# Transformer forward pass with differential attention, Fourier mixing, gMLP and relative-bias attention

A Trainium2 kernel in raw Bass, and a series of changes to it. Each change is traced through the code, then its result is given.

The kernel runs 256 tokens of width 1024 through a list of phases, and every engine except Pool walks the same sequence of beats with `walk`, partly unrolled and partly in `Fori` loops. The sync queue streams weight blocks into `RAW` slots, and VectorE forms `LO` as `RAW` minus `HI`. PE multiplies into the PSUM banks `G`, `U`, `M`, `R` and `ACC`, and ScalarE and VectorE evacuate them. VectorE and Pool build the relative-position bias `B1` during the first feed-forward phase, three heads on VectorE and one in a Pool loop, and Pool also raises the norm statistics to the power -0.5 and applies the gain and bias of the gMLP layer norm. Named semaphores, counted from zero over the whole run, order every handover between engines, and also dependent steps on one engine; Pool's bias loop uses drains for that.

## The inputs

The reference program's inputs, by name, type and shape:

~~~text
x: float32 [1, 256, 1024]
positions: int32 [1, 256]
rel_bias: float32 [32, 4]
ffn1_norm: float32 [1, 1024]
ffn1_wg: float32 [1, 1024, 2816]
ffn1_wu: float32 [1, 1024, 2816]
ffn1_wd: float32 [1, 2816, 1024]
mix_norm: float32 [1, 1024]
w_in: float32 [1, 1024, 4096]
lambda_q1: float32 [1, 64]
lambda_k1: float32 [1, 64]
lambda_q2: float32 [1, 64]
lambda_k2: float32 [1, 64]
subln_g: float32 [1, 128]
w_fourier_out: float32 [1, 512, 1024]
w_attn_out: float32 [1, 512, 1024]
w_out: float32 [1, 1024, 1024]
ffn2_norm: float32 [1, 1024]
ffn2_wg: float32 [1, 1024, 2816]
ffn2_wu: float32 [1, 1024, 2816]
ffn2_wd: float32 [1, 2816, 1024]
final_norm: float32 [1024]
a_norm_g_2: float32 [1, 1024]
a_w_in_2: float32 [1, 1024, 6144]
a_ln_g_2: float32 [1, 2048]
a_ln_b_2: float32 [1, 2048]
a_w_s_2: float32 [1, 16, 128, 128]
a_b_s_2: float32 [1, 16, 128]
a_w_out_2: float32 [1, 2048, 1024]
kv_norm_g_2: float32 [1024]
w_kv_2: float32 [1024, 2048]
b_norm_g_2: float32 [1, 1024]
b_w_qz_2: float32 [1, 1024, 2048]
b_rel_bias_2: float32 [1, 16, 513]
b_w_out_2: float32 [1, 1024, 1024]
final_norm_g_2: float32 [1024]
~~~

## The kernel

This version passes the check below. Parts that the changes do not touch are left out, as marked.

~~~python
from contextlib import ExitStack
import numpy as np
import concourse.bass as bass
from concourse import mybir
from concourse.alu_op_type import AluOpType as ALU
P = 128
TOK = 256
NT = TOK // P
D = 1024
KD = D // P
BC = 256
FF = 2816
HEADS1, VDIM1, DH = 4, 128, 64
HEADS2 = 16
AW = 2048
CHUNK = 64
NREL2 = 513
LAMBDA_INIT = 0.2
NEG = -1e30
N_FROM = [1, 2, 3, 4, 5, 6, 7, 8, 12, 16, 23, 32, 46, 64, 91]
BUCKETS = list(range(15, -1, -1)) + list(range(17, 32))
STEPS = [1 - n for n in N_FROM[::-1]] + N_FROM
NSTEP = len(STEPS)
class Phase:
    def __init__(self, name, expands, contract, n, norm=None):
        self.name, self.expands, self.contract, self.n = name, expands, contract, n
        self.kinds = expands + ([contract] if contract else [])
        self.slot = dict(self.kinds)
# ... lines 29 to 37 left out
PHASES = [
# ... lines 39 to 46 left out
NSLOT = 5
BEATS = [b for ph in PHASES for b in ph.beats()]
PH = {ph.name: ph for ph in PHASES}
DMAS = {"yab": 2}
# ... lines 51 to 57 left out
    if _ph.contract:
        _expanded += _ph.n
SEMS = """x_in const_in gain bias_pos ident zeros
 res ssq var rsqrt half xn xt_ps xt_hi xt_lo out_done
 silu act_b h hh hl bias_tmp0
 m2_ta m2_tb
 lam lam_act bias_prep bias_dve bias_mask bias_tmp bias_acc bias_stage
 m_q m_k m_v m_uf m_s m_add m_max m_neg m_exp m_rcp m_c2 m_t2 m_attn m_pT_ps m_pT m_pv m_on m_sq m_ssq m_onn m_oT m_oT_hi m_oT_lo
 m_t1_ps m_t1a m_t1b m_ft_ps m_ft_hi m_ft_lo
 a_v a_sum a_mu a_sq a_var a_par a_ws a_wt_ps a_wt a_vn a_vg a_vs a_mix a_mx a_zu
 b_hb b_mask b_k b_q b_v b_s b_add b_max b_neg b_exp b_rcp b_pT_ps b_pTa b_pTb b_pv b_oz b_ozz b_ozT b_sz
""".split()
def build(nc, T, out):
    f32, f32r, i32 = mybir.dt.float32, mybir.dt.float32r, mybir.dt.int32
    ACT, AX = mybir.ActivationFunctionType, mybir.AxisListType
    ctx = ExitStack()
    with ctx:
        KB = 1024
        cursor = [-(-nc.sbuf_base // 64) * 64]
        def at(name, cols, dt, offset):
            return nc.alloc_sbuf_tensor_at(name, [P, cols], dt, offset=offset)
        def region(size):
            cursor[0] += -(-size // 32) * 32
            assert cursor[0] <= nc.sbuf_usable_end
            return cursor[0] - -(-size // 32) * 32
        def sb(name, cols, dt=f32):
            return at(name, cols, dt, region(4 * cols))
        RAW = [sb(f"raw{s}", KD * BC) for s in range(4)]
        HI = [sb(f"hi{s}", KD * BC, f32r) for s in range(4)]
        LO = [sb(f"lo{s}", KD * BC, f32r) for s in range(4)]
        X = sb("residual", NT * D)
        XN = sb("xn", NT * D)
        XT = [sb("xT_hi", KD * TOK, f32r), sb("xT_lo", KD * TOK, f32r)]
        GAIN = [sb("gain0", D), sb("gain1", D)]
        SA, SB, H = sb("stage_a", 512), sb("stage_b", 512), sb("h", 512)
        HH, HL = sb("h_hi", 512, f32r), sb("h_lo", 512, f32r)
        IDENT = sb("ident", P)
        ZERO = at("zero", P, mybir.dt.bfloat16, region(2 * P))
        ST = sb("stats", 112)
        HALF = sb("minus_half", 4)
        r0 = region(16 * KB)
        XK = [at("xTk_hi", KD * TOK, f32r, r0), at("xTk_lo", KD * TOK, f32r, r0 + 8 * KB)]
        FT = [at("fourierT_hi", 4 * TOK, f32r, r0), at("fourierT_lo", 4 * TOK, f32r, r0 + 4 * KB)]
        OT = [at("attnT_hi", 4 * TOK, f32r, r0 + 8 * KB), at("attnT_lo", 4 * TOK, f32r, r0 + 12 * KB)]
        VG = at("v_gelu", NT * AW, f32, r0)
# ... lines 103 to 106 left out
        UF = at("ufT", 512, f32, a0 + 16 * KB)
        CC = at("dft_ch", 256, f32, a0 + 18 * KB)
        CS = at("dft_tok", NT * 2 * TOK, f32, a0 + 19 * KB)
        PT1 = [at("attnT_a", 512, f32, a0 + 23 * KB), at("attnT_b", 512, f32, a0 + 25 * KB)]
        SUBG = at("subln", VDIM1, f32, a0 + 27 * KB)
        LQ = at("lambda_in", 4 * DH, f32, a0 + 27 * KB + 512)
        REL = at("rel", NT * TOK, f32, a0 + 29 * KB)
        BTMP = at("bias_step", 4 * 512, f32, a0 + 31 * KB)
        STAB = at("step_table", NSTEP * 5, f32, a0 + 39 * KB)
        SSTG = at("step_now", 5, f32, a0 + 39 * KB + 640)
        RBI = at("rel_bias", 32 * HEADS1, f32, a0 + 39 * KB + 704)
        POS = at("positions", 3 * TOK + 8, i32, a0 + 40 * KB + 256)
        APAR = at("ln_slices", 3 * BC, f32, a0)
        WS = at("ws", 2 * P, f32, a0 + 3 * KB)
        WT = at("wsT", 2 * P, f32, a0 + 4 * KB)
        VN = at("v_norm", 512, f32, a0 + 5 * KB)
        VL = at("v_ln", 512, f32, a0 + 7 * KB)
        MX = at("mixed", 512, f32, a0 + 9 * KB)
        HB = at("bias2", HEADS2 * TOK, f32, a0)
        PTB = at("probsT1", 4 * 2 * P, f32, a0 + 16 * KB)
# ... lines 127 to 129 left out
        G, U, M, R = [ctx.enter_context(nc.psum_tensor(n, [P, 512], f32)) for n in ("pG", "pU", "pM", "pR")]
        ACC = [ctx.enter_context(nc.psum_tensor(f"pAcc{i}", [P, 512], f32)) for i in range(4)]
        XBANK = [G, U, M, R]
        VSUM = ST[:, 96:112]
        sem = {n: ctx.enter_context(nc.semaphore("s_" + n)) for n in SEMS}
        full = [ctx.enter_context(nc.semaphore(f"s_full{s}")) for s in range(NSLOT)]
        s_hi = [ctx.enter_context(nc.semaphore(f"s_hi{s}")) for s in range(NSLOT)]
        s_lo = [ctx.enter_context(nc.semaphore(f"s_lo{s}")) for s in range(NSLOT)]
        used = [ctx.enter_context(nc.semaphore(f"s_used{s}")) for s in range(NSLOT)]
        s_par = [ctx.enter_context(nc.semaphore(f"s_par{n}")) for n in range(3)]
        def wait(e, name, n):
            if not isinstance(n, int) or n > 0:
                e.wait_ge(sem[name], n)
        def inc(ins, name, n=1):
            return ins.then_inc(sem[name], n)
        def wait_used(e, ph, kind, i):
            s = ph.slot[kind]
            e.wait_ge(used[s], ph.uses0[s] + i + 1)
        def v3(ap, a):
            return ap.rearrange("p (a c) -> p a c", a=a)
        def fbc(ap, n):
            return ap.unsqueeze(2).broadcast_to([ap.shape[0], ap.shape[1], n])
        def walk(e, first, before, after, ahead, lead, tail_loop):
            for b in BEATS[:min(lead, 2)]:
                ahead(e, *b)
            pos = 0
            first(e, PHASES[0])
            if lead:
                ahead(e, *BEATS[2])
            for np_, ph in enumerate(PHASES):
                flat = ph.beats()
                end_pos = pos + len(flat)
                def straight(lst):
                    nonlocal pos
                    for b in lst:
                        before(e, *b)
                        after(e, *b)
                        if pos == end_pos - 1 and np_ + 1 < len(PHASES):
                            first(e, PHASES[np_ + 1])
                        if pos + lead < len(BEATS):
                            ahead(e, *BEATS[pos + lead])
                        pos += 1
                ne = len(ph.expands)
                if ph.contract and ph.n > 3:
                    straight(flat[:ne])
                    end = ph.n - tail_loop
                    body = len(ph.kinds)
                    def spot(k, i):
                        kind = ph.kinds[k % body][0]
                        i = i + k // body
                        return (ph, kind, i - 1) if k % body == ne else (ph, kind, i)
                    with e.Fori(1, end) as i:
                        for k in range(body):
                            before(e, *spot(k, i))
                            after(e, *spot(k, i))
                            if lead:
                                ahead(e, *spot(k + lead, i))
                    pos += body * (end - 1)
                    straight(flat[ne + body * (end - 1):])
                else:
                    straight(flat)
        def nothing(*_):
            pass
        def cols_of(w, j, k=KD):
            return w.rearrange("(k p) c -> p k c", p=P)[:, :, bass.ts(j, BC)]
        def rows_of(w, j):
            return w.rearrange("(n r p) c -> p n r c", r=2, p=P)[:, j, :, :]
        w_in, a_in, w_kv, w_qz = T["w_in"][0], T["a_w_in_2"][0], T["w_kv_2"], T["b_w_qz_2"][0]
        SOURCE = {
# ... lines 199 to 224 left out
        GAINS = ["ffn1_norm", "mix_norm", "ffn2_norm", "final_norm", "a_norm_g_2", "kv_norm_g_2", "b_norm_g_2",
                 "final_norm_g_2"]
        def load_gain(sp, n):
            w = T[GAINS[n]]
            w = w if len(w.shape) == 1 else w[0]
            wait(sp, "xn", 2 * (n - 1))
            inc(sp.dma_start(GAIN[n % 2][:, :], w.partition_broadcast(P)), "gain", 16)
        def load_block(sp, ph, kind, i):
# ... lines 233 to 241 left out
            if kind == "yab":
                sp.dma_start(dst[:, 0:4, :], cols_of(T["w_fourier_out"][0], i, 4)).then_inc(full[s], 16)
                sp.dma_start(dst[:, 4:8, :], cols_of(T["w_attn_out"][0], i, 4)).then_inc(full[s], 16)
            else:
                sp.dma_start(dst, SOURCE[ph.name, kind](i)).then_inc(full[s], 16)
        def load_mix_params(pool, i):
            for n, w in enumerate((T["a_ln_g_2"][0], T["a_ln_b_2"][0], T["a_b_s_2"][0].rearrange("h t -> (h t)"))):
                pool.dma_start(APAR[:, n * BC:(n + 1) * BC],
                               w[bass.ts(i, BC)].partition_broadcast(P)).then_inc(s_par[n], 16)
            ws = T["a_w_s_2"][0].rearrange("(n h) t s -> t n h s", h=2)
            inc(pool.dma_start(v3(WS[:, :], 2), ws[:, i, :, :]), "a_ws", 16)
# ... lines 253 to 259 left out
        def split_lo(dve, ph, kind, i):
            s = ph.slot[kind]
            dve.wait_ge(s_hi[s], ph.uses0[s] + i + 1)
            dve.tensor_tensor(LO[s][:, :], RAW[s][:, :], HI[s][:, :].bitcast(f32),
                              ALU.subtract).then_inc(s_lo[s], 1)
        def ready(pe, ph, kind, i):
            s = ph.slot[kind]
            pe.wait_ge(s_lo[s], ph.uses0[s] + i + 1)
            return s
# ... lines 269 to 301 left out
        def open_acc(pe, ph):
            for b in ACC:
                pe.matmul(b[:, :], ZERO[:, :], ZERO[:, 0:1].broadcast_to([P, 512]), start=True, stop=False,
                          skip_group_check=True)
        NORMT = {"ffn1": [0], "mixin": [1], "ffn2": [2], "vgate": [3], "chunk": [4, 5]}
        def pe_first(pe, ph):
            for q in NORMT.get(ph.name, []):
                for t in range(NT):
                    g = q if q < 3 else q + 1
                    wait(pe, "xn", 2 * g + t + 1)
                    for half in range(2):
# ... lines 313 to 315 left out
                        for k in range(4):
                            last = pe.transpose(XBANK[b][:, k * P:(k + 1) * P],
                                                XN[:, t * D + (4 * half + k) * P:t * D + (4 * half + k + 1) * P],
                                                IDENT[:, :])
                        inc(last, "xt_ps")
            if ph.name == "gmlp":
                wait(pe, "a_v", 16)
            if ph.contract and ph.name != "gates":
                open_acc(pe, ph)
        def mm32(pe, o, a, b, start=True, stop=True):
            return pe.matmul(o, a, b, start=start, stop=stop)
        def m_scores(pe, j):
            wait(pe, "m_q", j + 1)
            wait(pe, "m_k", j + 1)
            wait(pe, "m_pT", 2 * j)
            for h in range(2):
                for s in range(2):
                    r = slice(s * DH, (s + 1) * DH)
                    for qt in range(NT):
                        last = mm32(pe, ACC[2 * h + s][:, qt * TOK:(qt + 1) * TOK],
                                    QT1[r, h * TOK + qt * P:h * TOK + (qt + 1) * P], KT1[r, h * TOK:(h + 1) * TOK])
                    inc(last, "m_s")
        def m_dft1(pe, j):
            wait(pe, "m_uf", j + 1)
            wait(pe, "const_in", 16 * 7)
            wait(pe, "m_v", j + 1)
            for t, bank in enumerate((M, R)):
                for g in range(2):
                    last = mm32(pe, bank[:, g * 256:(g + 1) * 256],
                                UF[:, g * TOK + t * P:g * TOK + (t + 1) * P], CC[:, :])
            inc(last, "m_t1_ps")
        def m_dft2(pe, j):
# ... lines 348 to 365 left out
        PVB, OTB = (U, ACC[2]), (G, ACC[3])
# ... lines 367 to 384 left out
        def b_scores(pe, i):
# ... lines 386 to 395 left out
            for bank, heads in ((G, (0, 2)), (U, (1, 3))):
# ... lines 397 to 401 left out
                inc(last, "b_s")
            wait(pe, "b_s", 4 * i + 1)
            tile0((1, 3))
        def b_pT(pe, i):
# ... lines 406 to 415 left out
        def b_pv(pe, i):
# ... lines 417 to 425 left out
            inc(last, "b_pv")
        def b_ozT(pe, i):
            wait(pe, "b_ozz", i + 1)
            for r in range(2):
                for qt in range(NT):
                    last = pe.transpose(R[:, r * TOK + qt * P:r * TOK + (qt + 1) * P],
                                        H[:, qt * BC + r * P:qt * BC + (r + 1) * P], IDENT[:, :])
            inc(last, "b_ozT")
# ... lines 434 to 545 left out
        def norm_act(act, g, add_res):
            for t in range(NT):
                if add_res is not None:
                    wait(act, "res", 4 * add_res + 2 * t + 2)
                elif g == 0:
                    wait(act, "x_in", 16)
                inc(act.activation(XN[:, t * D:(t + 1) * D], X[:, t * D:(t + 1) * D], ACT.Square,
                                   accum_out=ST[:, 4 * g + t:4 * g + t + 1]), "ssq")
        SSQ0 = {0: 0, 1: 2, 2: 4, 3: 6, 4: 8, 5: 10, 7: 12}
        RSQRT = {("norm", g, t): (32 + 2 * g + t, 1) for g in (0, 1) for t in range(NT)}
# ... lines 556 to 559 left out
        RS_ORDER = list(RSQRT)
        def rsqrt(dve, what, ssq, scale, eps):
            c, w = RSQRT[what]
            k = RS_ORDER.index(what)
            inc(dve.tensor_scalar(ST[:, c:c + w], ssq, scale, eps, ALU.mult, ALU.add), "var")
            wait(dve, "rsqrt", k + 1)
        def rsqrt_pool(pool, *whats):
            for what in whats:
                c, w = RSQRT[what]
                wait(pool, "var", RS_ORDER.index(what) + 1)
                inc(pool.tensor_tensor(ST[:, c:c + w], ST[:, c:c + w], HALF[:, 0:w], ALU.pow), "rsqrt")
        def norm_dve(dve, g, to=None, reuse=False, eps=1e-6):
            dst = XN if to is None else to
            for t in range(NT):
                r = ST[:, 32 + 2 * g + t:32 + 2 * g + t + 1]
                if reuse:
                    r = ST[:, 32 + 2 * (g - 1) + t:32 + 2 * (g - 1) + t + 1]
                    wait(dve, "xt_ps", 4 * 4 + 2 * t + 2)
                else:
                    wait(dve, "ssq", SSQ0[g] + t + 1)
                    rsqrt(dve, ("norm", g, t), ST[:, 4 * g + t:4 * g + t + 1], 1.0 / D, eps)
                wait(dve, "gain", 16 * (g + 1))
                sl = slice(t * D, (t + 1) * D)
                inc(dve.scalar_tensor_tensor(out=dst[:, sl], in0=X[:, sl], scalar=r, in1=GAIN[g % 2][:, :],
                                             op0=ALU.mult, op1=ALU.mult), "xn")
        def residual_dve(dve, r, ph, scale):
            wait_used(dve, ph, ph.contract[0], ph.n - 1)
            for t in range(NT):
                for n in range(2):
                    sl = slice(t * D + n * 512, t * D + (n + 1) * 512)
                    inc(dve.scalar_tensor_tensor(out=X[:, sl], in0=ACC[2 * t + n][:, :], scalar=scale,
                                                 in1=X[:, sl], op0=ALU.mult, op1=ALU.add), "res")
        def xt_dst(x, b):
            t, half = b // 2, b % 2
            return v3(x[:, :], KD)[:, 4 * half:4 * half + 4, t * P:(t + 1) * P]
        def split_x_act(act, q, x):
            for b in range(4):
                wait(act, "xt_ps", 4 * q + b + 1)
                inc(act.activation(xt_dst(x[0], b), v3(XBANK[b][:, :], 4), ACT.Copy), "xt_hi")
        def split_x_dve(dve, q, x):
            for b in range(4):
                wait(dve, "xt_hi", 4 * q + b + 1)
                inc(dve.tensor_tensor(xt_dst(x[1], b), v3(XBANK[b][:, :], 4),
                                      xt_dst(x[0], b).bitcast(f32), ALU.subtract), "xt_lo")
# ... lines 604 to 626 left out
        def bias_prepare(dve):
            wait(dve, "bias_pos", 64)
            kh, kl = POS[:, TOK:2 * TOK], POS[:, 2 * TOK:3 * TOK]
            q0 = 3 * TOK
            inc(dve.tensor_scalar(kh, POS[:, 0:TOK], 12, None, ALU.arith_shift_right), "bias_tmp0")
            inc(dve.tensor_scalar(kl, POS[:, 0:TOK], 4095, None, ALU.bitwise_and), "bias_tmp0")
            inc(dve.tensor_scalar(POS[:, q0 + 2:q0 + 4], POS[:, q0:q0 + 2], 12, None, ALU.arith_shift_right), "bias_tmp0")
            inc(dve.tensor_scalar(POS[:, q0 + 4:q0 + 6], POS[:, q0:q0 + 2], 4095, None, ALU.bitwise_and), "bias_tmp0")
            wait(dve, "bias_tmp0", 4)
            QF = ST[:, 96:100]
            inc(dve.tensor_copy(QF, POS[:, q0 + 2:q0 + 6]), "bias_tmp0")
            wait(dve, "bias_tmp0", 5)
            for t in range(NT):
                inc(dve.tensor_scalar(BTMP[:, t * TOK:(t + 1) * TOK], kh, ST[:, 96 + t:97 + t], 4096.0,
                                      ALU.subtract, ALU.mult), "bias_tmp0")
            wait(dve, "bias_tmp0", 7)
            for t in range(NT):
                inc(dve.scalar_tensor_tensor(out=REL[:, t * TOK:(t + 1) * TOK], in0=kl, scalar=ST[:, 98 + t:99 + t],
                                             in1=BTMP[:, t * TOK:(t + 1) * TOK], op0=ALU.subtract, op1=ALU.add),
                    "bias_tmp0")
            rises = STAB[:, 0:4 * NSTEP]
            h4 = HEADS1
            n = len(N_FROM)
            for s in range(n):
                hi_b, lo_b = BUCKETS[s + 1], BUCKETS[s]
                inc(dve.tensor_tensor(rises[:, s * h4:(s + 1) * h4], RBI[:, hi_b * h4:(hi_b + 1) * h4],
                                      RBI[:, lo_b * h4:(lo_b + 1) * h4], ALU.subtract), "bias_tmp0")
            inc(dve.tensor_tensor(rises[:, n * h4:(n + 1) * h4], RBI[:, 17 * h4:18 * h4], RBI[:, 0:h4], ALU.subtract),
                "bias_tmp0")
            inc(dve.tensor_tensor(rises[:, (n + 1) * h4:NSTEP * h4], RBI[:, 18 * h4:32 * h4],
                                  RBI[:, 17 * h4:31 * h4], ALU.subtract), "bias_tmp0")
            wait(dve, "bias_tmp0", 9 + n + 2)
            inc(dve.tensor_copy(ST[:, 100:101], ST[:, 96:97]), "bias_prep", 2)
        POOL_HEAD = HEADS1 - 1
        def bias_start(dve):
            for h in range(POOL_HEAD):
                c = BUCKETS[0] * HEADS1 + h
                inc(dve.tensor_scalar(B1[:, :].rearrange("p (t h k) -> p t h k", t=NT, h=HEADS1)[:, :, h, :],
                                      v3(REL[:, :], NT), 0.0, RBI[:, c:c + 1], ALU.mult, ALU.add), "bias_dve")
        def bias_step(dve, s):
            mask = BTMP[:, 512:1024]
            wait(dve, "bias_dve", 3 * s + 3)
            inc(dve.tensor_scalar(mask, REL[:, :], STAB[:, bass.ds(4 * NSTEP + s, 1)], None, ALU.is_ge), "bias_mask")
            wait(dve, "bias_mask", s + 1)
            for h in range(POOL_HEAD):
                acc = B1[:, :].rearrange("p (t h k) -> p t h k", t=NT, h=HEADS1)[:, :, h, :]
                inc(dve.scalar_tensor_tensor(out=acc, in0=v3(mask, NT), scalar=STAB[:, bass.ds(4 * s + h, 1)],
                                             in1=acc, op0=ALU.mult, op1=ALU.add), "bias_dve")
        def dve_first(dve, ph):
            n = ph.name
            if n == "ffn1":
                norm_dve(dve, 0)
                split_x_dve(dve, 0, XT)
                bias_prepare(dve)
                bias_start(dve)
            elif n == "mixin":
                residual_dve(dve, 0, PH["ffn1"], 0.5)
                norm_dve(dve, 1)
                split_x_dve(dve, 1, XT)
                lambda_dve(dve)
            elif n == "ffn2":
                residual_dve(dve, 1, PH["gates"], 1.0)
                norm_dve(dve, 2)
                split_x_dve(dve, 2, XT)
            elif n == "vgate":
                residual_dve(dve, 2, PH["ffn2"], 0.5)
                norm_dve(dve, 3, to=X)
                norm_dve(dve, 4)
                split_x_dve(dve, 3, XT)
            elif n == "chunk":
                residual_dve(dve, 3, PH["gmlp"], 1.0)
                norm_dve(dve, 5)
                split_x_dve(dve, 4, XK)
                norm_dve(dve, 6, reuse=True)
                split_x_dve(dve, 5, XT)
        LAM = 64
        def lambda_dve(dve):
            wait(dve, "const_in", 16 * 7)
            for n in range(2):
                a = LQ[:, 2 * n * DH:(2 * n + 1) * DH]
                inc(dve.tensor_tensor(a, a, LQ[:, (2 * n + 1) * DH:(2 * n + 2) * DH], ALU.mult), "lam")
            wait(dve, "lam", 2)
            for n in range(2):
                inc(dve.tensor_reduce(ST[:, LAM + n:LAM + n + 1], LQ[:, 2 * n * DH:(2 * n + 1) * DH], AX.X, ALU.add),
                    "lam")
            wait(dve, "lam_act", 1)
            inc(dve.tensor_tensor(ST[:, LAM + 4:LAM + 5], ST[:, LAM + 3:LAM + 4], ST[:, LAM + 2:LAM + 3],
                                  ALU.subtract), "lam")
            wait(dve, "lam", 5)
            inc(dve.tensor_scalar(ST[:, LAM + 5:LAM + 6], ST[:, LAM + 4:LAM + 5], -LAMBDA_INIT, None, ALU.add), "lam")
            inc(dve.tensor_scalar(SUBG[:, :], SUBG[:, :], 1.0 - LAMBDA_INIT, None, ALU.mult), "lam")
        def lambda_act(act):
            wait(act, "lam", 4)
            inc(act.activation(ST[:, LAM + 2:LAM + 4], ST[:, LAM:LAM + 2], ACT.Exp), "lam_act")
        def h_hi(act, ph, i):
            if not isinstance(i, int) or i:
                wait_used(act, ph, ph.contract[0], i - 1)
            wait(act, "h", ph.exp0 + i + 1)
            inc(act.activation(HH[:, :], H[:, :], ACT.Copy), "hh")
        def h_lo(dve, ph, i):
            wait(dve, "hh", ph.exp0 + i + 1)
            inc(dve.tensor_tensor(HL[:, :], H[:, :], HH[:, :].bitcast(f32), ALU.subtract), "hl")
# ... lines 729 to 735 left out
        def act_before(act, ph, kind, i):
            pass
        def act_after(act, ph, kind, i):
# ... lines 739 to 750 left out
            elif n == "mixin":
                if kind == "q":
                    wait_used(act, ph, kind, i)
                    wait(act, "m_s", 4 * i)
                    inc(act.activation(QT1[:, :], G[:, :], ACT.Copy, scale=DH ** -0.5), "m_q")
                    if i == 1:
# ... lines 757 to 790 left out
            elif n == "vgate":
# ... lines 792 to 797 left out
                if c == 7:
                    wait(act, "a_mu", 2)
                    for t in range(NT):
                        if t:
                            wait(act, "a_sq", t)
                        inc(act.activation(XN[:, :], VG[:, t * AW:(t + 1) * AW], ACT.Square,
                                           bias=ST[:, 70 + t:71 + t], accum_out=ST[:, 72 + t:73 + t]), "a_sq")
            elif n == "gmlp":
                if kind == "z":
# ... lines 807 to 809 left out
                elif kind == "u":
                    wait_used(act, ph, kind, i)
                    wait(act, "h", ph.exp0 + i)
                    inc(act.activation(SB[:, :], U[:, :], ACT.Gelu_apprx_tanh), "act_b")
                    if is0:
                        h_hi(act, ph, 0)
                elif not last:
                    h_hi(act, ph, i + 1)
            else:
                if kind == "k":
                    wait_used(act, ph, kind, i)
                    wait(act, "b_s", 4 * i)
                    if is0:
                        wait(act, "h", ph.exp0)
                    inc(act.activation(SB[:, :], G[:, :], ACT.Copy), "b_k")
                elif kind == "q":
                    wait_used(act, ph, kind, i)
                    inc(act.activation(GAIN[0][:, 0:512], U[:, :], ACT.Copy, scale=DH ** -0.5), "b_q")
                    if not is0:
                        h_hi_chunk(act, ph, i - 1)
                elif kind == "v":
                    wait_used(act, ph, kind, i)
                    wait(act, "b_pv", i)
                    inc(act.activation(XN[:, 1536:2048], M[:, :], ACT.Copy), "b_v")
                    for c in range(8):
                        h = c % 4
                        o = XN[:, h * TOK:(h + 1) * TOK] if c < 4 else XN[:, D + h * P:D + (h + 1) * P]
                        if c % 4 == 0:
                            wait(act, "b_neg", 2 * i + c // 4 + 1)
# ... lines 839 to 851 left out
        def m_pT_act(act, j):
            wait(act, "m_pv", j)
            wait(act, "m_pT_ps", 2 * j + 1)
            inc(act.activation(PT1[0][:, :], ACC[0][:, :], ACT.Copy), "m_pT")
            wait(act, "m_pT_ps", 2 * j + 2)
            inc(act.activation(PT1[1][:, :], ACC[1][:, :], ACT.Copy), "m_pT")
        def ft_act(act, j):
            wait(act, "m_ft_ps", j + 1)
            inc(act.activation(FT[0][:, 2 * j * TOK:2 * (j + 1) * TOK], R[:, :], ACT.Copy), "m_ft_hi")
        def oT_act(act, j):
            wait(act, "m_oT", j + 1)
            inc(act.activation(OT[0][:, 2 * j * TOK:2 * (j + 1) * TOK], OTB[j][:, :], ACT.Copy), "m_oT_hi")
# ... lines 864 to 868 left out
        def h_hi_chunk(act, ph, i):
            wait(act, "b_ozT", i + 1)
            if not isinstance(i, int) or i:
                wait_used(act, ph, "bout", i - 1)
            inc(act.activation(HH[:, :], R[:, :], ACT.Copy), "hh")
        def m_softmax_dve(dve, j):
            if j:
                wait(dve, "m_pT_ps", 2 * j)
            wait(dve, "bias_acc", 1 + NSTEP)
            wait(dve, "bias_dve", 3 + 3 * NSTEP)
            for h in range(2):
                rows = v3(XN[:, h * D:(h + 1) * D], 4)
                for st in range(2):
                    wait(dve, "m_s", 4 * j + 2 * h + st + 1)
                    bias = B1[:, :].rearrange("p (t h k) -> p t h k", t=NT, h=HEADS1)[:, :, 2 * j + h, :]
                    inc(dve.tensor_tensor(rows[:, st::2, :], v3(ACC[2 * h + st][:, :], NT), bias, ALU.add), "m_add")
                wait(dve, "m_add", 4 * j + 2 * h + 2)
                mx = ST[:, 80 + 4 * h:84 + 4 * h]
                inc(dve.tensor_reduce(mx, rows, AX.X, ALU.max), "m_max")
                wait(dve, "m_max", 2 * j + h + 1)
                inc(dve.tensor_scalar(mx, mx, -1.0, None, ALU.mult), "m_neg")
        def m_attn_dve(dve, j):
            wait(dve, "m_exp", 8 * j + 8)
            inc(dve.reciprocal(ST[:, 88:96], ST[:, 88:96]), "m_rcp")
            wait(dve, "m_rcp", j + 1)
            wait(dve, "lam", 7)
            for b in range(4):
                c = ST[:, 89 + 2 * b:90 + 2 * b]
                inc(dve.tensor_tensor(c, c, ST[:, LAM + 5:LAM + 6], ALU.mult), "m_c2")
            for b in range(4):
                e1, e2 = XN[:, b * 512:b * 512 + TOK], XN[:, b * 512 + TOK:(b + 1) * 512]
                wait(dve, "m_c2", 4 * j + b + 1)
                inc(dve.tensor_scalar(e2, e2, ST[:, 89 + 2 * b:90 + 2 * b], None, ALU.mult), "m_t2")
                wait(dve, "m_t2", 4 * j + b + 1)
                inc(dve.scalar_tensor_tensor(out=e1, in0=e1, scalar=ST[:, 88 + 2 * b:89 + 2 * b], in1=e2,
                                             op0=ALU.mult, op1=ALU.add), "m_attn")
        def ft_dve(dve, j):
            sl = slice(2 * j * TOK, 2 * (j + 1) * TOK)
            wait(dve, "m_ft_hi", j + 1)
            inc(dve.tensor_tensor(FT[1][:, sl], R[:, :], FT[0][:, sl].bitcast(f32), ALU.subtract), "m_ft_lo")
# ... lines 909 to 925 left out
        def oT_dve(dve, j):
            sl = slice(2 * j * TOK, 2 * (j + 1) * TOK)
            wait(dve, "m_oT_hi", j + 1)
            inc(dve.tensor_tensor(OT[1][:, sl], OTB[j][:, :], OT[0][:, sl].bitcast(f32), ALU.subtract), "m_oT_lo")
        def dve_before(dve, ph, kind, i):
            if ph.name == "gmlp" and kind == "z":
                wait(dve, "a_wt_ps", i + 1)
                wait(dve, "a_mix", i)
                r3, w3 = v3(R[:, 0:2 * P], 2), v3(WT[:, :], 2)
                inc(dve.tensor_copy(w3[0:CHUNK, :, :], r3[0:CHUNK, :, :]), "a_wt")
                inc(dve.tensor_copy(w3[CHUNK:P, :, CHUNK:P], r3[CHUNK:P, :, CHUNK:P]), "a_wt")
                wait(dve, "a_vg", i)
                for t in range(NT):
                    inc(dve.tensor_scalar(VN[:, t * BC:(t + 1) * BC],
                                          v3(VG[:, :], NT)[:, t, bass.ts(i, BC)], ST[:, 70 + t:71 + t],
                                          ST[:, 72 + t:73 + t], ALU.add, ALU.mult), "a_vn")
        def b_after_v(dve, i):
            wait(dve, "b_pT_ps", 3 * i)
            hb = HB[:, bass.ts(i, 4 * TOK)].rearrange("p (h k) -> p h k", h=4)
            for n, bank in enumerate((G, U)):
                wait(dve, "b_s", 4 * i + n + 2)
                inc(dve.tensor_tensor(v3(XN[:, 0:D], 4)[:, n::2, ::-1], v3(bank[:, :], 2)[:, :, ::-1],
                                      hb[:, n::2, :], ALU.add), "b_add")
            wait(dve, "b_add", 3 * i + 2)
            inc(dve.tensor_reduce(ST[:, 80:84], v3(XN[:, 0:D], 4), AX.X, ALU.max), "b_max")
            wait(dve, "b_max", 2 * i + 1)
            inc(dve.tensor_scalar(ST[:, 80:84], ST[:, 80:84], -1.0, None, ALU.mult), "b_neg")
            wait(dve, "b_s", 4 * i + 4)
            inc(dve.tensor_tensor(v3(XN[:, D:1536], 4)[:, :, ::-1], v3(R[:, :], 4)[:, :, ::-1], hb[:, :, 0:P],
                                  ALU.add), "b_add")
            wait(dve, "b_add", 3 * i + 3)
            inc(dve.tensor_reduce(ST[:, 84:88], v3(XN[:, D:1536], 4), AX.X, ALU.max), "b_max")
            wait(dve, "b_max", 2 * i + 2)
            inc(dve.tensor_scalar(ST[:, 84:88], ST[:, 84:88], -1.0, None, ALU.mult), "b_neg")
        def b_oz_dve(dve, i):
            wait(dve, "b_pv", i + 1)
            for t in range(NT):
                inv = ST[:, 92 - 4 * t:96 - 4 * t]
                inc(dve.tensor_tensor(v3(H[:, t * BC:(t + 1) * BC], 4), v3(R[:, t * BC:(t + 1) * BC], 4),
                                      fbc(inv, DH), ALU.mult), "b_oz")
            wait(dve, "b_oz", 2 * (i + 1))
            wait(dve, "b_sz", i + 1)
            inc(dve.tensor_tensor(H[:, :], H[:, :], SA[:, :], ALU.mult), "b_ozz")
        def b_hl_dve(dve, ph, i):
            wait(dve, "hh", ph.exp0 + i + 1)
            inc(dve.tensor_tensor(HL[:, :], R[:, :], HH[:, :].bitcast(f32), ALU.subtract), "hl")
        def b_pT_dve(dve, i):
            wait(dve, "b_pT_ps", 3 * i + 3)
            inc(dve.tensor_copy(GAIN[0][:, 512:1024], R[:, :]), "b_pTb")
        def dve_after(dve, ph, kind, i):
            n = ph.name
            is0 = isinstance(i, int) and i == 0
            last = isinstance(i, int) and i == ph.n - 1
            if n == "ffn1":
                s = (0 if kind == "gate" else 1) if is0 and kind != "down" else \
                    3 * i - 1 + (kind == "up") if kind != "down" else 3 * i + 4
                if not isinstance(s, int) or s < NSTEP:
                    bias_step(dve, s)
            if n in ("ffn1", "ffn2"):
                if kind == "up":
                    wait_used(dve, ph, kind, i)
                    wait(dve, "silu", ph.exp0 + i + 1)
                    wait(dve, "hl", ph.exp0 + i)
                    inc(dve.tensor_tensor(H[:, :], U[:, :], SA[:, :], ALU.mult), "h")
                    if is0:
                        h_lo(dve, ph, 0)
                elif kind == "down" and not last:
                    h_lo(dve, ph, i + 1)
            elif n == "mixin":
# ... lines 995 to 1045 left out
            elif n == "gmlp":
                if kind == "z":
                    wait(dve, "a_mix", i + 1)
                    wait(dve, "h", ph.exp0 + i)
                    dve.wait_ge(s_par[2], 16 * (i + 1))
# ... lines 1051 to 1068 left out
            else:
# ... lines 1070 to 1073 left out
                elif kind == "v":
# ... lines 1075 to 1080 left out
                    inc(dve.reciprocal(ST[:, 88:96], ST[:, 88:96]), "b_rcp")
                elif kind == "z" and is0:
                    b_pT_dve(dve, 0)
                elif kind == "bout":
                    if not last:
                        b_pT_dve(dve, i + 1)
                    if isinstance(i, int) and i == ph.n - 2:
                        b_oz_dve(dve, ph.n - 1)
                        b_hl_dve(dve, ph, ph.n - 1)
        block = ctx.enter_context(nc.Block())
        @block.sync
        def _(sp):
            inc(sp.dma_start(v3(X[:, :], NT), T["x"][0].rearrange("(t p) d -> p t d", p=P)), "x_in", 16)
            load_gain(sp, 0)
            def sp_first(e, ph):
                if ph.name == "ffn1":
                    load_gain(e, 1)
                elif ph.name == "gates":
                    load_gain(e, 2)
                elif ph.name == "ffn2":
                    load_gain(e, 3)
                elif ph.name == "vgate":
                    load_gain(e, 4)
                elif ph.name == "gmlp":
                    load_gain(e, 5)
                    load_gain(e, 6)
            walk(sp, sp_first, nothing, nothing, load_block, 3, 1)
            load_gain(sp, 7)
            for t in range(NT):
                wait(sp, "xn", 2 * 7 + t + 1)
                inc(sp.dma_start(out[0].rearrange("(t p) d -> t p d", p=P)[t], XN[:, t * D:(t + 1) * D]),
                    "out_done", 16)
            wait(sp, "out_done", 32)
        @block.gpsimd
        def _(pool):
            inc(pool.memset(IDENT[:, :], 0.0), "ident")
            inc(pool.memset(HALF[:, :], -0.5), "half")
            inc(pool.memset(ZERO[:, :], 0.0), "zeros")
            wait(pool, "ident", 1)
            inc(pool.affine_select(out=IDENT[:, :], in_=IDENT[:, :], compare_op=ALU.not_equal, fill=1.0, base=0,
                                   pattern=[[-1, P]], channel_multiplier=1), "ident")
            wait(pool, "half", 1)
            rsqrt_pool(pool, ("norm", 0, 0), ("norm", 0, 1))
            wait(pool, "bias_prep", 2)
            acc = B1[:, :].rearrange("p (t h k) -> p t h k", t=NT, h=HEADS1)[:, :, POOL_HEAD, :]
            c = BUCKETS[0] * HEADS1 + POOL_HEAD
            inc(pool.tensor_scalar(acc, v3(REL[:, :], NT), 0.0, RBI[:, c:c + 1], ALU.mult, ALU.add), "bias_acc")
            with pool.Fori(0, NSTEP) as j:
                pool.drain()
                inc(pool.tensor_copy(SSTG[:, 0:1], STAB[:, bass.ds(4 * j + POOL_HEAD, 1)]), "bias_stage")
                inc(pool.tensor_copy(SSTG[:, 4:5], STAB[:, bass.ds(4 * NSTEP + j, 1)]), "bias_stage")
                pool.drain()
                inc(pool.tensor_scalar(BTMP[:, 0:512], REL[:, :], SSTG[:, 4:5], SSTG[:, 0:1], ALU.is_ge, ALU.mult),
                    "bias_tmp")
                pool.drain()
                inc(pool.tensor_tensor(acc, acc, v3(BTMP[:, 0:512], NT), ALU.add), "bias_acc")
            rsqrt_pool(pool, *RS_ORDER[2:RS_ORDER.index(("ln",)) - 2])
            wait(pool, "res", 12)
            load_mix_params(pool, 0)
            rsqrt_pool(pool, *RS_ORDER[RS_ORDER.index(("ln",)) - 2:RS_ORDER.index(("ln",)) + 1])
            def layer_norm_affine(i):
                wait(pool, "a_vn", 2 * i + 2)
                pool.wait_ge(s_par[0], 16 * (i + 1))
                pool.wait_ge(s_par[1], 16 * (i + 1))
                g = APAR[:, 0:BC].unsqueeze(1).broadcast_to([P, NT, BC])
                b = APAR[:, BC:2 * BC].unsqueeze(1).broadcast_to([P, NT, BC])
                inc(pool.tensor_tensor(v3(VL[:, :], NT), v3(VN[:, :], NT), g, ALU.mult), "a_vg")
                wait(pool, "a_vg", i + 1)
                inc(pool.tensor_tensor(v3(VL[:, :], NT), v3(VL[:, :], NT), b, ALU.add), "a_vs")
            with pool.Fori(0, PH["gmlp"].n - 1) as i:
                layer_norm_affine(i)
                wait(pool, "a_mx", i + 1)
                wait(pool, "a_wt_ps", i + 1)
                load_mix_params(pool, i + 1)
            layer_norm_affine(PH["gmlp"].n - 1)
            wait(pool, "res", 16)
            src = bass.AP(T["b_rel_bias_2"].tensor, P + 1, [[1, P], [NREL2, HEADS2], [1, TOK]])
            inc(pool.dma_start(v3(HB[:, :], HEADS2), src), "b_hb", 16)
            rsqrt_pool(pool, *RS_ORDER[-4:])
        @block.scalar
        def _(act):
            small = [(POS[:, 0:TOK], T["positions"][0].partition_broadcast(P)),
                     (POS[:, 3 * TOK:3 * TOK + NT], T["positions"][0].rearrange("(t p) -> p t", p=P)),
                     (RBI[:, :], T["rel_bias"].rearrange("b h -> (b h)").partition_broadcast(P)),
                     (STAB[:, 4 * NSTEP:5 * NSTEP], T["steps"].partition_broadcast(P)),
                     (LQ[:, 0:DH], T["lambda_q1"][0].partition_broadcast(P)),
                     (LQ[:, DH:2 * DH], T["lambda_k1"][0].partition_broadcast(P)),
                     (LQ[:, 2 * DH:3 * DH], T["lambda_q2"][0].partition_broadcast(P)),
                     (LQ[:, 3 * DH:4 * DH], T["lambda_k2"][0].partition_broadcast(P)),
                     (SUBG[:, :], T["subln_g"][0].partition_broadcast(P)),
                     (CC[:, :], T["dft_ch"]),
                     (CS[:, :].rearrange("p (t c k) -> p t c k", t=NT, c=2), T["dft_tok"])]
            small = [(d, a, "bias_pos" if n < 4 else "const_in") for n, (d, a) in enumerate(small)]
            for dst, src, name in small:
                inc(act.dma_start(dst, src, allow_slow_non_contiguous=True), name, 16)
            walk(act, act_first, act_before, act_after, split_hi, 3, 1)
            norm_act(act, 7, 4)
        @block.vector
        def _(dve):
            walk(dve, dve_first, dve_before, dve_after, split_lo, 3, 1)
            residual_dve(dve, 4, PH["chunk"], 1.0)
            norm_dve(dve, 7)
        @block.tensor
        def _(pe):
            wait(pe, "ident", 2)
            wait(pe, "zeros", 1)
            walk(pe, pe_first, pe_before, pe_after, nothing, 0, 0)
def kernel(**inputs):
# ... lines 1189 to 1193 left out
    ang_t = 2 * np.pi * (np.outer(tk, tk) % TOK) / TOK
    arrays["dft_ch"] = (np.concatenate([np.cos(ang_c), np.sin(ang_c)], 1) / np.sqrt(P * TOK)).astype(np.float32)
    dft = np.stack([np.cos(ang_t), -np.sin(ang_t)]).reshape(2, NT, P, TOK)
    arrays["dft_tok"] = np.ascontiguousarray(dft.transpose(2, 1, 0, 3)).astype(np.float32)
    arrays["steps"] = np.array(STEPS, np.float32)
    nc = bacc.Bacc("TRN2", target_bir_lowering=False, num_devices=1)
    T = {name: nc.dram_tensor("in_" + name, a.shape, mybir.dt.from_np(a.dtype), kind="ExternalInput").ap()
         for name, a in arrays.items()}
    out = nc.dram_tensor("out", (1, TOK, D), mybir.dt.float32, kind="ExternalOutput").ap()
# ... lines 1203 to 1206 left out
~~~

## The check

Each version is built for the chip and then run in the instruction-level simulator with its race detector on. The run must end, and the outputs must be finite and agree with the reference within bounds. A version can fail by a data race (a PSUM bank conflict among them), a semaphore race, a deadlock, NaN or inf, wrong values, a read of memory that it has not written, or a refusal by the build. The simulator fills memory that was never written with NaN and refuses most reads of bytes that still belong to an earlier tile.

## Change 1, to the kernel above

~~~diff
--- before.py
+++ after.py
@@ -61,7 +61,7 @@
  res ssq var rsqrt half xn xt_ps xt_hi xt_lo out_done
  silu act_b h hh hl bias_tmp0
  m2_ta m2_tb
- lam lam_act bias_prep bias_dve bias_mask bias_tmp bias_acc bias_stage
+ lam lam_act bias_prep bias_tmp bias_acc bias_stage
  m_q m_k m_v m_uf m_s m_add m_max m_neg m_exp m_rcp m_c2 m_t2 m_attn m_pT_ps m_pT m_pv m_on m_sq m_ssq m_onn m_oT m_oT_hi m_oT_lo
  m_t1_ps m_t1a m_t1b m_ft_ps m_ft_hi m_ft_lo
  a_v a_sum a_mu a_sq a_var a_par a_ws a_wt_ps a_wt a_vn a_vg a_vs a_mix a_mx a_zu
@@ -657,28 +657,12 @@
                                   RBI[:, 17 * h4:31 * h4], ALU.subtract), "bias_tmp0")
             wait(dve, "bias_tmp0", 9 + n + 2)
             inc(dve.tensor_copy(ST[:, 100:101], ST[:, 96:97]), "bias_prep", 2)
-        POOL_HEAD = HEADS1 - 1
-        def bias_start(dve):
-            for h in range(POOL_HEAD):
-                c = BUCKETS[0] * HEADS1 + h
-                inc(dve.tensor_scalar(B1[:, :].rearrange("p (t h k) -> p t h k", t=NT, h=HEADS1)[:, :, h, :],
-                                      v3(REL[:, :], NT), 0.0, RBI[:, c:c + 1], ALU.mult, ALU.add), "bias_dve")
-        def bias_step(dve, s):
-            mask = BTMP[:, 512:1024]
-            wait(dve, "bias_dve", 3 * s + 3)
-            inc(dve.tensor_scalar(mask, REL[:, :], STAB[:, bass.ds(4 * NSTEP + s, 1)], None, ALU.is_ge), "bias_mask")
-            wait(dve, "bias_mask", s + 1)
-            for h in range(POOL_HEAD):
-                acc = B1[:, :].rearrange("p (t h k) -> p t h k", t=NT, h=HEADS1)[:, :, h, :]
-                inc(dve.scalar_tensor_tensor(out=acc, in0=v3(mask, NT), scalar=STAB[:, bass.ds(4 * s + h, 1)],
-                                             in1=acc, op0=ALU.mult, op1=ALU.add), "bias_dve")
         def dve_first(dve, ph):
             n = ph.name
             if n == "ffn1":
                 norm_dve(dve, 0)
                 split_x_dve(dve, 0, XT)
                 bias_prepare(dve)
-                bias_start(dve)
             elif n == "mixin":
                 residual_dve(dve, 0, PH["ffn1"], 0.5)
                 norm_dve(dve, 1)
@@ -874,8 +858,6 @@
         def m_softmax_dve(dve, j):
             if j:
                 wait(dve, "m_pT_ps", 2 * j)
-            wait(dve, "bias_acc", 1 + NSTEP)
-            wait(dve, "bias_dve", 3 + 3 * NSTEP)
             for h in range(2):
                 rows = v3(XN[:, h * D:(h + 1) * D], 4)
                 for st in range(2):
@@ -959,6 +941,7 @@
             inc(dve.tensor_scalar(ST[:, 84:88], ST[:, 84:88], -1.0, None, ALU.mult), "b_neg")
         def b_oz_dve(dve, i):
             wait(dve, "b_pv", i + 1)
+            wait(dve, "b_ozT", i)
             for t in range(NT):
                 inv = ST[:, 92 - 4 * t:96 - 4 * t]
                 inc(dve.tensor_tensor(v3(H[:, t * BC:(t + 1) * BC], 4), v3(R[:, t * BC:(t + 1) * BC], 4),
@@ -976,11 +959,6 @@
             n = ph.name
             is0 = isinstance(i, int) and i == 0
             last = isinstance(i, int) and i == ph.n - 1
-            if n == "ffn1":
-                s = (0 if kind == "gate" else 1) if is0 and kind != "down" else \
-                    3 * i - 1 + (kind == "up") if kind != "down" else 3 * i + 4
-                if not isinstance(s, int) or s < NSTEP:
-                    bias_step(dve, s)
             if n in ("ffn1", "ffn2"):
                 if kind == "up":
                     wait_used(dve, ph, kind, i)
@@ -1122,18 +1100,23 @@
             wait(pool, "half", 1)
             rsqrt_pool(pool, ("norm", 0, 0), ("norm", 0, 1))
             wait(pool, "bias_prep", 2)
-            acc = B1[:, :].rearrange("p (t h k) -> p t h k", t=NT, h=HEADS1)[:, :, POOL_HEAD, :]
-            c = BUCKETS[0] * HEADS1 + POOL_HEAD
-            inc(pool.tensor_scalar(acc, v3(REL[:, :], NT), 0.0, RBI[:, c:c + 1], ALU.mult, ALU.add), "bias_acc")
+            b1 = B1[:, :].rearrange("p (t h k) -> p t h k", t=NT, h=HEADS1)
+            for h in range(HEADS1):
+                c = BUCKETS[0] * HEADS1 + h
+                inc(pool.tensor_scalar(b1[:, :, h, :], v3(REL[:, :], NT), 0.0, RBI[:, c:c + 1], ALU.mult, ALU.add),
+                    "bias_acc")
             with pool.Fori(0, NSTEP) as j:
                 pool.drain()
-                inc(pool.tensor_copy(SSTG[:, 0:1], STAB[:, bass.ds(4 * j + POOL_HEAD, 1)]), "bias_stage")
+                inc(pool.tensor_copy(SSTG[:, 0:4], STAB[:, bass.ts(j, 4)]), "bias_stage")
                 inc(pool.tensor_copy(SSTG[:, 4:5], STAB[:, bass.ds(4 * NSTEP + j, 1)]), "bias_stage")
                 pool.drain()
-                inc(pool.tensor_scalar(BTMP[:, 0:512], REL[:, :], SSTG[:, 4:5], SSTG[:, 0:1], ALU.is_ge, ALU.mult),
-                    "bias_tmp")
+                for h in range(HEADS1):
+                    inc(pool.tensor_scalar(BTMP[:, h * 512:(h + 1) * 512], REL[:, :], SSTG[:, 4:5], SSTG[:, h:h + 1],
+                                           ALU.is_ge, ALU.mult), "bias_tmp")
                 pool.drain()
-                inc(pool.tensor_tensor(acc, acc, v3(BTMP[:, 0:512], NT), ALU.add), "bias_acc")
+                for h in range(HEADS1):
+                    inc(pool.tensor_tensor(b1[:, :, h, :], b1[:, :, h, :], v3(BTMP[:, h * 512:(h + 1) * 512], NT),
+                                           ALU.add), "bias_acc")
             rsqrt_pool(pool, *RS_ORDER[2:RS_ORDER.index(("ln",)) - 2])
             wait(pool, "res", 12)
             load_mix_params(pool, 0)
@@ -1142,6 +1125,7 @@
                 wait(pool, "a_vn", 2 * i + 2)
                 pool.wait_ge(s_par[0], 16 * (i + 1))
                 pool.wait_ge(s_par[1], 16 * (i + 1))
+                wait(pool, "a_mix", i)
                 g = APAR[:, 0:BC].unsqueeze(1).broadcast_to([P, NT, BC])
                 b = APAR[:, BC:2 * BC].unsqueeze(1).broadcast_to([P, NT, BC])
                 inc(pool.tensor_tensor(v3(VL[:, :], NT), v3(VN[:, :], NT), g, ALU.mult), "a_vg")
~~~

The change moves all four heads of the `B1` bias build onto the Pool loop, deletes the VectorE share and the two waits in `m_softmax_dve`, and adds waits on `b_ozT` and `a_mix`. Two things are to be checked: whether every Pool write to `B1` is ordered before `m_softmax_dve` reads it, and whether the drains keep each `BTMP` slice and `SSTG` column intact until its readers finish.

`rsqrt_pool(pool, ("norm", 0, 0), ("norm", 0, 1))` raises `rsqrt` to 2 ahead of the Pool loop; the third increment is issued behind it. Each Q7 core is strict FIFO and an instruction completes only when all eight cores have, so `rsqrt` at 3 covers all 4 + 4 * 30 writes to `B1`. `norm_dve(dve, 1)` waits for that 3 before raising `xn` to 3. `pe_first` for "mixin" waits for `xn` at 3 and 4, and `m_scores`, which needs that phase's `m_q`, raises the `m_s` that `m_softmax_dve` awaits. The read of `B1` follows every Pool write.

One drain stands before the `SSTG` copies, one before the four products, one before the four adds; the next trip opens with another. A drain, says the Trainium skill (PSUM — Partial Sum Buffer), waits until the engine is idle, so no column or slice is rewritten under a reader. The slices end at column 2048, the width of `BTMP`. VectorE's own use of `BTMP` ends within the 26 `bias_tmp0` increments awaited before `bias_prep`.

Verdict: it passes the check.

Result: the version passed the check.

## Change 2, on top of change 1

~~~diff
--- before.py
+++ after.py
@@ -941,7 +941,6 @@
             inc(dve.tensor_scalar(ST[:, 84:88], ST[:, 84:88], -1.0, None, ALU.mult), "b_neg")
         def b_oz_dve(dve, i):
             wait(dve, "b_pv", i + 1)
-            wait(dve, "b_ozT", i)
             for t in range(NT):
                 inv = ST[:, 92 - 4 * t:96 - 4 * t]
                 inc(dve.tensor_tensor(v3(H[:, t * BC:(t + 1) * BC], 4), v3(R[:, t * BC:(t + 1) * BC], 4),
@@ -1125,7 +1124,6 @@
                 wait(pool, "a_vn", 2 * i + 2)
                 pool.wait_ge(s_par[0], 16 * (i + 1))
                 pool.wait_ge(s_par[1], 16 * (i + 1))
-                wait(pool, "a_mix", i)
                 g = APAR[:, 0:BC].unsqueeze(1).broadcast_to([P, NT, BC])
                 b = APAR[:, BC:2 * BC].unsqueeze(1).broadcast_to([P, NT, BC])
                 inc(pool.tensor_tensor(v3(VL[:, :], NT), v3(VN[:, :], NT), g, ALU.mult), "a_vg")
~~~

The change removes the wait on `b_ozT` from `b_oz_dve` and the wait on `a_mix` from `layer_norm_affine`. Two things are to be checked: whether the transposes in `b_ozT` have finished reading `H` before the next `b_oz_dve` overwrites it, and whether the readers of `VL` for one block have finished before `layer_norm_affine` writes the next.

ScalarE's "q" beat of iteration i calls `h_hi_chunk(act, ph, i - 1)`, which waits for `b_ozT` at i. That count sits on the last of the four transposes reading `H` for i - 1, and PE completes them in program order. ScalarE's "v" beat comes later in its program order. It fills `XN[:, 1536:2048]` with the values for `b_pv`; `wait(act, "b_pv", i)` guards that overwrite. `b_pv` for i consumes values written behind the `b_ozT` wait, and `b_oz_dve` waits for `b_pv` at i + 1. The transposes are done with `H` before it is overwritten.

In `dve_before` for "z", `wait(dve, "a_mix", i)` stands ahead of the two `tensor_scalar` writes that raise `a_vn` to 2i + 2. `layer_norm_affine` still opens with `wait(pool, "a_vn", 2 * i + 2)`. Pool passes it only when `a_mix` has reached i, the very count the deleted line named, so `VL` of the preceding block has been consumed. Both deleted waits asked for counts already held.

Verdict: it passes the check.

Result: the version passed the check.

## Change 3, on top of change 1

~~~diff
--- before.py
+++ after.py
@@ -329,10 +329,10 @@
             wait(pe, "m_k", j + 1)
             wait(pe, "m_pT", 2 * j)
             for h in range(2):
-                for s in range(2):
-                    r = slice(s * DH, (s + 1) * DH)
-                    for qt in range(NT):
-                        last = mm32(pe, ACC[2 * h + s][:, qt * TOK:(qt + 1) * TOK],
+                for qt in range(NT):
+                    for s in range(2):
+                        r = slice(s * DH, (s + 1) * DH)
+                        last = mm32(pe, ACC[2 * h + qt][:, s * TOK:(s + 1) * TOK],
                                     QT1[r, h * TOK + qt * P:h * TOK + (qt + 1) * P], KT1[r, h * TOK:(h + 1) * TOK])
                     inc(last, "m_s")
         def m_dft1(pe, j):
~~~

The change reorders the loops of `m_scores` so that each `ACC` bank is chosen by query tile `qt` and its column half by map `s`. Two things are to be checked: whether the `m_s` increment on a bank's last matmul covers both halves its reader takes, and whether `m_softmax_dve` reads the banks in the same bank and column order as `m_scores` writes them.

For each `h` and `qt` the inner loop issues two matmuls, `s` = 0 then `s` = 1, into the two halves of `ACC[2 * h + qt]`, and `inc(last, "m_s")` sits on the second. The count per `j` is still four, one per bank. The halves, though, come from `r = slice(s * DH, (s + 1) * DH)`: partitions 0 to 63 for `s` = 0 and 64 to 127 for `s` = 1. These are two row tiles of the array, and both outputs cover all 128 partitions of one bank.

The Trainium skill (PSUM — Partial Sum Buffer) states that different row tiles may not access one bank at the same time and that software must order them. No wait stands between the two matmuls. The collision is met at the first pair, on `ACC[0]` with `h` = 0 and `qt` = 0.

The second place is also broken. `m_softmax_dve` reads bank `2 * h + st` as map `st` with query tiles in its halves, so bias and rows are mismatched. That harm needs a later VectorE read; the bank conflict comes first, on PE.

Verdict: it fails with a data race.

Result: the version failed with a data race.

~~~text
PsumBankConflict: PSUM bank conflict (core 0): PE WRITE(pAcc0) and the earlier PE WRITE(pAcc0) both use PSUM bank 4, partitions 0-31, and nothing orders them: the earlier instruction is PE instruction #1501 and engine PE is only synchronized with PE instructions through #1452. PSUM collision: two Tensor Engine matmuls from different row tiles (stationary operands at SBUF partitions 0 and 64, tiling mode 64x128) write the same PSUM bank quadrant (partitions 0-127 and 0-127) without ordering. The PE array runs different row tiles of one tiling mode concurrently; on trn2 this is NRT error 1004 (PSUM_COLLISION) at 4 or more fp32 columns per matmul and silently wrong sums at 1-2 columns. Order the two with a semaphore wait, or put them on different banks. (neuron-cc's scheduler fences such pairs, in a pass concourse does not run; Tile serializes the accesses to each PSUM bank.)
[cut]
~~~

## Change 4, on top of change 1

~~~diff
--- before.py
+++ after.py
@@ -802,7 +802,7 @@
             else:
                 if kind == "k":
                     wait_used(act, ph, kind, i)
-                    wait(act, "b_s", 4 * i)
+                    wait(act, "b_s", 3 * i)
                     if is0:
                         wait(act, "h", ph.exp0)
                     inc(act.activation(SB[:, :], G[:, :], ACT.Copy), "b_k")
~~~

The change lowers the `b_s` threshold that ScalarE awaits before copying `G` into `SB` in the chunk phase from `4 * i` to `3 * i`. Two things are to be checked: whether all `b_scores` reads of `SB` from the previous iteration are ordered before this write, and whether the `used` count awaited for `k` is reached only after those score matmuls on the PE.

`b_scores` raises `b_s` four times per iteration, so 4i means every score matmul of i - 1 has finished reading `SB`. In `b_after_v` for i - 1, VectorE waits for `b_s` at 4(i - 1) + 4 = 4i before adding the bias to `R`; the reduction and the second negation that raises `b_neg` to 2i follow. ScalarE, in its "v" beat of i - 1, waits at `c` = 4 for `b_neg` at 2(i - 1) + 2 = 2i.

The "k" beat of i comes after that "v" beat in ScalarE's strict FIFO program. By then `b_neg` has reached 2i, hence `b_s` has reached 4i. Neither the new threshold 3i nor the old one, 4i, asks for more than that count. The copy from `G` into `SB` cannot overtake a score matmul of i - 1.

`wait_used(act, ph, kind, i)` asks for `ph.uses0[s] + i + 1` uses of the "k" slot and guards the contents of `G` for iteration i. The protection of `SB` does not rest on it: the `b_neg` chain supplies that order alone. At i = 0 there are no earlier scores.

Verdict: it passes the check.

Result: the version passed the check.
